# A change to a kernel

A Trainium2 kernel in raw Bass. Each change is traced through the code before it is run; then its result is given, and at the end why.

## The inputs

From the reference program:

~~~python
D_MODEL = 1024
BATCH = 1
SEQ = 512
DEPTH = 2
CHUNK = 64
Q_BLOCK = 128
A_HEADS = 8
A_HEAD_DIM = 64
A_WIDTH = A_HEADS * A_HEAD_DIM
IDX_HEADS = 8
IDX_DIM = 64
TOPK_MAX = 256
B_HEADS = 8
B_Q_LORA = 384
B_KV_LORA = 256
B_NOPE = 64
B_ROPE = 32
B_QK = B_NOPE + B_ROPE
B_V = 64
B_WIDTH = B_HEADS * B_V
ROPE_BASE = 10000.0
REL_BUCKETS = 32
REL_MAX_DIST = 128
D_FF = 2816
CONV_W = 3
EPS = 1e-6
IN_SIZES = (A_WIDTH, A_WIDTH, A_WIDTH,
            IDX_HEADS * IDX_DIM, IDX_DIM, IDX_HEADS,
            B_Q_LORA, B_KV_LORA, B_ROPE,
            D_MODEL, D_MODEL)
IN_COLS = 3 * A_WIDTH + IDX_HEADS * IDX_DIM + IDX_DIM + IDX_HEADS + B_Q_LORA + B_KV_LORA + B_ROPE + 2 * D_MODEL
DEPTH_2 = 1
HEAD_DIM = 64
DIL_PATTERNS = ((128, 1), (512, 4), (2048, 16))
DIL_BLOCK = 128
B_KV_HEADS = 2
B_GROUP = B_HEADS // B_KV_HEADS
CMP_LEN = 32
CMP_STRIDE = 16
CMP_HIDDEN = 128
SEL_BLOCK = 64
SEL_TOPN = 16
SEL_Q_CHUNK = 64
CMP_OVERLAP = (1.0, 2.0, 2.0, 2.0, 1.0)
WIN_LEN = 512
def setup_inputs(seed=0):
    out = dict(first_inputs(seed))
    for name, value in second_inputs(seed + 1).items():
        if name != "x":
            out[name + "_2"] = value
    return out
def setup_inputs(seed=0):
    import zlib
    import numpy as np
    out = dict(_drawn_inputs(seed))
    spreads = {}
    factors = {'rel_bias': 4.186,
     'norm_mix': 2.941,
     'a_q_norm': 8.0,
     'a_k_norm': 8.0,
     'b_cq_norm': 8.0,
     'b_ckv_norm': 8.0,
     'b_q_norm': 8.0,
     'b_k_norm': 8.0,
     'b_gate': 8.0,
     'conv_b': 4.359,
     'norm1_g_2': 8.0,
     'rel_bias_2': 5.532,
     'cmp_k_b1_2': 23.528,
     'cmp_v_b1_2': 64.0,
     'norm2_g_2': 4.819,
     'norm_f_g_2': 7.439}
    for name, (base, spread) in spreads.items():
        noise = np.random.default_rng([zlib.crc32(name.encode()), seed]).standard_normal(out[name].shape)
        drawn = base * np.exp(spread * noise) if base else spread * noise
        out[name] = jnp.asarray(drawn.astype(out[name].dtype))
    for name, factor in factors.items():
        out[name] = (out[name] * factor).astype(out[name].dtype)
    return out
~~~

## The kernel

This version passes the check below. Parts that the changes do not touch are left out, as marked.

~~~python
from contextlib import ExitStack
import numpy as np
import concourse.bass as bass
from concourse import mybir
F32 = mybir.dt.float32
F32R = mybir.dt.float32r
ALU = mybir.AluOpType
ACT = mybir.ActivationFunctionType
P = 128
S = 512
D = 1024
DC = D // P
LAYERS = 2
# ... lines 14 to 68 left out
W1_BLOCKS = dict(qi=32, misc=8, cq=24, ckv=16, qa=32, uqr=6, uqn=12, kn=8, fill=6, ka=32, va=32, vb=8, pad=24, merge=192,
                 out=64, up=352, down=176)
W1_TILES = sum(W1_BLOCKS.values()) // WT
W2_BLOCKS = dict(aq0=16, kc=8, vc=8, ksl=8, kw=8, bq0=8, v2=32, bq=24, aq=16, ak=24, av=32, ak3=8, out=64, up=352, down=176,
# ... lines 73 to 94 left out
def plan_first():
# ... lines 96 to 106 left out
    for part, (first, n) in enumerate(HALVES):
        t += [(("up", j), "v") for j in range(2 * first, 2 * (first + n))]
        t += [(("down", part, j), "v") for j in range(DC)]
    return t
def plan_second():
# ... lines 112 to 117 left out
    for part, (first, n) in enumerate(HALVES):
        for j in range(first, first + n):
            t += [(("gate", j), "a"), (("upp", j), "v")]
# ... lines 121 to 138 left out
MIX, FFN = 0, 1
class Norms:
    def __init__(self, sem):
# ... lines 142 to 146 left out
        self.corrected = sem("corrected")
    def wait_square(self, eng, L, which, k):
        eng.wait_ge(self.square_ready, L * 2 * DC + (which * DC + k + 1))
    def wait_added(self, eng, L, which, k):
        eng.wait_ge(self.square_added, L * 2 * (DC - 2) + (which * (DC - 2) + k))
    def wait_summed(self, eng, L, which):
        eng.wait_ge(self.square_used, L * 2 + (which + 1))
    def wait_root(self, eng, L, which):
        eng.wait_ge(self.root_ready, L * 2 + (which + 1))
    def wait_halved(self, eng, L, which):
        eng.wait_ge(self.root_halved, L * 2 + (which + 1))
# ... lines 158 to 192 left out
def two_blocks_kernel(nc, x_t, stream, w1, w2, par1, par2, consts, rows32, rows8, tables, spread, out_t, rows, scratch):
    with ExitStack() as ctx:
        def sb(name, shape, dt=F32):
            return ctx.enter_context(nc.sbuf_tensor(name, shape, dt))
        def sem(name):
            return ctx.enter_context(nc.semaphore(name))
# ... lines 199 to 208 left out
        newton = sb("newton", [P, S])
# ... lines 210 to 218 left out
        stat = [ctx.enter_context(nc.psum_tensor(f"stat{i}", [P, S], F32)) for i in range(2)]
# ... lines 220 to 234 left out
        def product(n):
            return turn[0] if n else stat[0]
# ... lines 237 to 261 left out
        bias_parts = ((stat[1], 0, HEADS, 0, 0, S), (psum[2], 0, 2 * HEADS, HEADS, WIN, S),
# ... lines 263 to 271 left out
        A = Section(sem, "one_", LAYERS, plan_first(), GROUPS_1)
        B = Section(sem, "two_", 1, plan_second(), GROUPS_2)
        norms = Norms(sem)
# ... lines 275 to 306 left out
        compressed_done = sem("compressed_done")
        compressed_copied = sem("compressed_copied")
        cmp_score = sem("cmp_score")
        cmp_masked = sem("cmp_masked")
        cmp_exp = sem("cmp_exp")
        cmp_prob = sem("cmp_prob")
        cmp_turn = sem("cmp_turn")
        cmp_taken = sem("cmp_taken")
        keys_done = sem("keys_done")
        keys_taken = sem("keys_taken")
        selected = sem("selected")
        rope_raw = sem("rope_raw")
        rope_ready = sem("rope_ready")
        row_square = sem("row_square")
        row_used = sem("row_used")
        row_root = sem("row_root")
        row_ready = sem("row_ready")
        spread_done = sem("spread_done")
        spread_taken = sem("spread_taken")
        load_spread = sem("load_spread")
        latent_ready = sem("latent_ready")
        normed = sem("normed")
        normed_hi = sem("normed_hi")
        h_ready = sem("h_ready")
# ... lines 331 to 336 stand in the diff
        conv_seed = sem("conv_seed")
        silu_done = sem("silu_done")
        hid_done = sem("hid_done")
        merged_done = sem("merged_done")
        gelu_arg = sem("gelu_arg")
        gelu_tanh = sem("gelu_tanh")
        gelu_done = sem("gelu_done")
        gates_ready = sem("gates_ready")
        waited = sem("waited")
        banks_left = sem("banks_left")
        values_done = sem("values_done")
        values_taken = sem("values_taken")
        out_ready = sem("out_ready")
        out_done = sem("out_done")
        block = ctx.enter_context(nc.Block())
        def row_slot(key):
            n = SQUARE_AT[key] % SQUARE_SLOTS
            return sq[:, n, :] if n < 3 else work[:, 5, :]
        def share(g, part):
            _, _, at, width = part
            at += g % 3 * SHARE
            if g % 3 == 2:
                return sq[:, :, :].rearrange("p c n -> p (c n)")[:, at - 2 * SHARE:at - 2 * SHARE + width]
            return work[:, :, :].rearrange("p c n -> p (c n)")[:, at:at + width]
        def score_bank(j, group):
            return psum[j][:, 0:parts_of(group)[j][3]]
        def turn_bank(j):
            return (turn + [stat[1]])[min(j, 2)]
        token_halves = (slice(0, S // 2), slice(S // 2, S))
        def block_bank(n):
            return (turn + stat)[n]
        def latent_bank(name, k):
            return (stat[1] if k % 2 == 0 else turn[1 if name == "cq" else 0])[:, :]
        def plain(eng):
            eng.sem_inc(waited, 1)
# ... lines 372 to 406 left out
        def _(pe):
# ... lines 408 to 419 left out
            def stage(sec, L, tiles, base):
                def weight(i=None, per=0, wide=1):
# ... lines 422 to 424 left out
                    if b % WT == 0:
                        value = L * tiles + (base + n + 1)
                        if i is not None:
# ... lines 428 to 437 left out
                def linear(key, rhs, nk, m=P, ready=None, signal=h_ready, after={}):
                    ps = bank(key)
                    for k in range(nk):
                        w = weight()
                        if ready is not None:
# ... lines 443 to 448 left out
                def linear_pair(keys, rhs, nk, ready=None, signal=h_ready, beside={}, used=False, tokens=slice(0, S),
                                left=None):
                    banks = [bank(key) for key in keys]
                    for k in range(nk):
                        if k in beside:
                            beside[k]()
                        for n, ps in enumerate(banks):
# ... lines 456 to 458 left out
                            if ready is not None and ps is banks[0]:
# ... lines 460 to 465 left out
                def token_major(name, lhs, nk, width=S, beside=None):
                    for k in range(nk):
                        if beside is not None and k in beside:
# ... lines 469 to 476 left out
                def norm_sum(L, which):
                    norms.wait_added(pe, L, which, DC - 2)
                    plain(pe)
                    pe.matmul(stat[which % 2][:, :], ones, newton[:, :], start=True, stop=False)
                    norms.wait_square(pe, L, which, DC - 1)
                    plain(pe)
                    pe.matmul(stat[which % 2][:, :], ones, sq[:, (DC - 1) % 3, :], start=False, stop=True)\
                      .then_inc(norms.square_used, 1)
                def row_wait(key):
                    pe.wait_ge(row_square, L * len(SQUARES) + SQUARE_AT[key] + 1)
                def latent_sums(name, n, g):
                    for k in range(n):
                        row_wait((name, k))
                        pe.matmul(stat[1][32 * g:32 * g + 32, :], cols(cst, C_BOTH + 2, 32), row_slot((name, k)),
                                  start=(k == 0), stop=(k == n - 1), skip_group_check=True).then_inc(row_used, 1)
                def head_sums(name, at, bank, first, last):
                    for c in range(4):
                        row_wait((name, c))
                        pe.matmul(stat[bank][32 * c:32 * c + 32, :], cols(cst, C_PAIR + at, 32), row_slot((name, c)),
                                  start=first, stop=last, skip_group_check=True).then_inc(row_used, 1)
                def rope_sums(name, at, first):
                    for c in range(4):
# ... lines 499 to 502 left out
                        ins = pe.matmul(stat[1][32 * c:32 * c + 32, :], cst[r, C_QUAD + at:C_QUAD + at + 32],
# ... lines 504 to 521 left out
                def attention(score, values, turned, last, beside={}, ready=None, opening=None):
# ... lines 523 to 530 left out
                    def turns(g):
                        parts = parts_of(sec.groups[g])
                        for j in range(4):
                            if (g, j) == (0, 2) and ready is not None:
# ... lines 535 to 544 left out
                    def products(g):
                        group = sec.groups[g]
                        parts, unit = parts_of(group), sum(closes(other) for other in sec.groups[:g])
                        bank = stat[0]
# ... lines 549 to 551 left out
                        opened = opens(group) and opening is not None and opening(bank, group)
# ... lines 553 to 588 left out
            with pe.Fori(0, LAYERS) as L:
# ... lines 590 to 670 left out
                def values(b):
                    def products():
# ... lines 673 to 678 left out
                        for k in range(KVLC):
                            ins = matmul(stat[b % 2][:, :], ckv(k, slice(b * P, (b + 1) * P)), value_weights[k], start=(k == 0),
# ... lines 681 to 744 left out
                for part, (first, n) in enumerate(HALVES):
                    n0 = A.tile_no(("up", 2 * first))
                    v0, at = A.release[n0][1], state["block"]
                    if part == 0:
                        linear_pair((("up", 0), ("up", 1)), h_ffn, DC, ready=L * 5 * DC + 3 * DC,
                                    beside={2: lambda: norm_sum(L, FFN)}, used=True)
                        linear_pair((("up", 2), ("up", 3)), h_ffn, DC, ready=L * 5 * DC + 4 * DC)
# ... lines 752 to 779 left out
            hidden = stat[0][:, 0:2 * P]
# ... lines 781 to 841 left out
            def last_keys(part):
                def products():
                    for k in (2 * part, 2 * part + 1):
                        ins = matmul(stat[0][:, :], weight(), h_mix(k), start=(k == 0), stop=(k == DC - 1),
# ... lines 846 to 889 left out
            for part, (first, n) in enumerate(HALVES):
                n0 = B.tile_no(("gate", first))
                v0, a0, at = B.release[n0 + 1][1] - 1, B.release[n0][1] - 1, state["block"]
                if part == 0:
                    linear_pair((("gate", 0), ("upp", 0)), h_ffn, DC, ready=LAYERS * 5 * DC + 2 * DC,
                                beside={2: lambda: norm_sum(LAYERS, FFN)}, used=True)
                    linear_pair((("gate", 1), ("upp", 1)), h_ffn, DC, ready=LAYERS * 5 * DC + 3 * DC)
# ... lines 897 to 914 left out
        def _(act):
            act.dma_start(p1[:, :], par1).then_inc(load_p1, 16)
            for dst, src in ((onehot[:, 0:2 * WIN], rows32), (tab[:, :], tables), (rowmask[:, 0:2 * WIN], rows8)):
                act.dma_start(dst, src).then_inc(load_small, 16)
            act.dma_start(spread_in, spread).then_inc(load_spread, 16)
            act.dma_start(p2[:, :], par2).then_inc(load_p2, 16)
            def load_strips(dst, t, signal):
# ... lines 922 to 925 left out
                act.dma_start(dst[:, :, :], src).then_inc(signal, 16)
            def square(L, which, k):
                if k >= 3:
                    norms.wait_added(act, L, which, max(k - 3, 1))
                act.activation(sq[:, k % 3, :], x[:, k, :], ACT.Square).then_inc(norms.square_ready, 1)
            def raw_upper(base, k, gain, dst):
                plain(act)
                act.activation(dst(k)[0], x[:, k, :], ACT.Identity, scale=gain(k))
                if k >= 2:
                    act.wait_ge(h_ready, base + (k - 1))
                    plain(act)
                act.activation(turn[k % 2][:, :], x[:, k, :], ACT.Identity, scale=gain(k)).then_inc(raw_done, 1)
            def root(L, which):
                norms.wait_summed(act, L, which)
                act.activation(rstd[:, :], stat[which % 2][:, :], ACT.Abs_reciprocal_sqrt, scale=1.0 / D, bias=eps)
                act.drain()
                act.activation(newton[:, :], rstd[:, :], ACT.Square).then_inc(norms.root_ready, 1)
                act.activation(rstd[:, :], rstd[:, :], ACT.Copy, scale=-0.5 / D).then_inc(norms.root_halved, 1)
            def load_table(function):
                act.activation(small[:, 100:101], eps, function)
            def row_square_of(L, key, src):
                n = SQUARE_AT[key]
                if n >= SQUARE_SLOTS:
                    act.wait_ge(row_used, L * len(SQUARES) + n - SQUARE_SLOTS + 1)
                act.activation(row_slot(key), src, ACT.Square, scale=WIDTHS[key[0]] ** -0.5).then_inc(row_square, 1)
            def row_root_of(L, norm, rows=P):
                n = ROW_NORMS.index(norm)
                act.wait_ge(row_used, L * len(SQUARES) + SQUARE_AT[dict(lat=("ckv", 1), qk=("ka", 3), b=("kn", 3))[norm]] + 1)
                if n >= 1:
                    act.wait_ge(row_ready, L * len(ROW_NORMS) + n)
                act.activation(rstd[0:rows, :], stat[ROW_STAT[norm]][0:rows, :], ACT.Abs_reciprocal_sqrt, scale=1.0,
# ... lines 957 to 962 stand in the diff
                        if k < DC - 1:
                            act.wait_ge(h_used, used + (k + 1))
                        else:
                            last()
                    act.wait_ge(normed, base + (k + 1))
                    act.activation(dst(k)[0], turn[k % 2][:, :], ACT.Copy).then_inc(normed_hi, 1)
                    if k in beside:
                        beside[k]()
            def p1col(L, c):
                return p1[:, bass.ds(L * PC_N + c, 1)]
            def take(sec, L, key, dst, rows=P):
                act.activation(dst, psum[sec.tile_no(key) % 4][0:rows, :], ACT.Copy).then_inc(sec.taken["a"], 1)
            def attention(sec, L, turned, beside={}):
                def take_turned(g):
                    parts = parts_of(sec.groups[g])
                    if g >= SLOTS:
                        act.wait_ge(sec.pv_done, L * sec.n + (g - SLOTS + 1))
                    for j in range(3):
                        act.wait_ge(sec.turn_done, L * 3 * sec.n + (3 * g + j + 1))
                        _, _, at, width = parts[j]
                        at, width = at + g % SLOTS * SHARE, width * (1 + (j == 2))
                        act.activation(turned[:, at:at + width], turn_bank(j)[:, 0:width], ACT.Copy)\
                           .then_inc(sec.turn_taken, 1)
                def exponentials(g):
                    for j, part in enumerate(parts_of(sec.groups[g])):
                        act.wait_ge(sec.score_taken, L * 4 * sec.n + (4 * g + j + 1))
                        c = g % 2 * 4 + j
                        act.activation(share(g, part), share(g, part), ACT.Exp, scale=-1.0, bias=negmax[:, c:c + 1],
# ... lines 991 to 1011 left out
            with act.Fori(0, LAYERS) as L:
                def take_tile(key, dst, rows=P):
                    A.wait_done(act, L, key)
                    take(A, L, key, dst, rows)
                def take_queries(c):
                    def copy():
                        A.wait_done(act, L, ("qi", c))
                        act.activation(qi[:, c, P:S], psum[A.tile_no(("qi", c)) % 4][:, P:S], ACT.Copy)\
                           .then_inc(A.taken["a"], 1)
                    return copy
                def square_and_take(key, dst):
                    A.wait_done(act, L, key)
                    row_square_of(L, key, psum[A.tile_no(key) % 4][:, :])
                    take(A, L, key, dst)
# ... lines 1026 to 1030 left out
                act.activation(misc[0:HD, 0, :], both[0:HD, :], ACT.Copy)
                act.activation(ki[HD:P, 0, :], both[HD:P, :], ACT.Copy).then_inc(A.taken["a"], 1)
                def latent_upper(name, n, dst):
                    m = ("cq", "ckv").index(name)
                    for k in range(n):
                        count = L * (QLC + KVLC) + m * QLC + k + 1
                        act.wait_ge(latent_raw, count)
                        act.activation(dst(k)[0], latent_bank(name, k), ACT.Copy).then_inc(latent_hi, 1)
# ... lines 1039 to 1052 left out
                for r in range(2):
                    A.wait_done(act, L, ("uqr", r))
                    act.activation(qr[:, r, :], psum[A.tile_no(("uqr", r)) % 4][:, :], ACT.Copy).then_inc(rope_raw, 1)
# ... lines 1056 to 1069 left out
                for b in range(QB):
                    take_tile(("va", b), va[:, b, :])
                load_strips(strips, 0, strips_in)
                def take_values(n):
                    def copies():
                        for b in (2 * n, 2 * n + 1):
                            act.wait_ge(values_done, L * QB + b + 1)
                            act.activation(vb[:, b, :], stat[b % 2][:, :], ACT.Copy).then_inc(values_taken, 1)
                    return copies
                attention(A, L, turned1, {0: take_values(0), 1: take_values(1)})
                load_table(ACT.Sigmoid)
                norm_upper(L * 3 * DC + DC, h_ffn)
                A.wait_done(act, L, ("pb", 0))
                act.activation(stat[1][:, :], psum[A.tile_no(("pb", 0)) % 4][:, :], ACT.Copy).then_inc(A.taken["a"], 1)
                for j in range(DC):
                    for g, name in ((1, "gb"), (0, "ga")):
                        A.wait_done(act, L, (name, j))
                        if j >= 2 and g == 1:
                            act.wait_ge(merged_done, L * DC + j - 1)
                        c = L * PC_N + (PC_GATE + g * DC + j)
                        act.activation(work[:, 2 * (j % 2) + g, :], psum[A.tile_no((name, j)) % 4][:, :], ACT.Sigmoid,
                                       bias=p1[:, bass.ds(c, 1)]).then_inc(A.taken["a"], 1)
                for k in range(DC):
                    A.wait_taken(act, L, ("out", k))
                    raw_upper(L * 5 * DC + 3 * DC, k, lambda k: p1col(L, PC_FFN + k), h_ffn)
# ... lines 1095 to 1100 stand in the diff
                    n0 = A.tile_no(("up", 2 * first))
                    v0 = A.release[n0][1]
                    with act.Fori(0, n // 2) as i:
                        for s in range(4):
                            act.wait_ge(A.tile_done, L * A.tiles + i * 4 + (n0 + s + 1))
                            c = L * PC_N + i * 16 + (PC_CONV + 8 * first + 4 * s)
                            act.activation(work[:, s, :], psum[(n0 + s) % 4][:, :], ACT.Identity,
                                           scale=p1[:, bass.ds(c + 2, 1)], bias=p1[:, bass.ds(c + 3, 1)])\
                               .then_inc(conv_seed, 1)
                            if s >= 2:
                                g = 2 * (s - 2) + 1
                                act.wait_ge(A.taken["v"], L * A.count["v"] + i * 4 + (v0 + g))
                                act.activation(work[:, s + 2, :], work[:, g, :], ACT.Silu).then_inc(silu_done, 1)
                        act.wait_ge(hid_done, L * FC + i * 2 + (first + 2))
                for k in range(DC):
                    A.wait_taken(act, L, ("down", 1, k))
                    raw_upper(L * 5 * DC + 5 * DC, k, lambda k: p1col(L, PC_N + PC_MIX + k), h_mix)
                    square(L + 1, MIX, k)
            act.dma_start(w1_in, w1).then_inc(load_w1, 16)
            act.dma_start(w2_in, w2).then_inc(load_w2, 16)
            root(LAYERS, MIX)
            norm_upper(LAYERS * 3 * DC, h_mix, LAYERS * 2 * (DC - 1), lambda: B.wait_done(act, 0, ("aq", 1)))
            def block_uppers(first):
                for n in range(first, first + 2):
                    act.wait_ge(blocks_raw, n + 1)
                    act.activation(blocks_hi[:, :, 32 * n:32 * n + 32],
                                   block_bank(n)[:, :].rearrange("p (k n) -> p k n", n=32), ACT.Copy).then_inc(blocks_upper, 1)
            def first_group(name, dst):
                B.wait_done(act, 0, (name,))
                ps = psum[B.tile_no((name,)) % 4]
                for half in (slice(0, HD), slice(HD, P)):
                    ins = act.activation(dst[half, 0, :], ps[0:HD, :], ACT.Copy)
# ... lines 1133 to 1139 left out
            for n in range(8):
                act.activation(w1_hi[:, n, :], w1_in[:, n, :], ACT.Copy)
# ... lines 1142 to 1144 left out
                act.activation(turn[n % 2][:, :], w1_in[:, n, :], ACT.Copy).then_inc(w1_upper, 1)
            act.wait_ge(load_w2, 16)
            act.activation(w2_hi, w2_in, ACT.Copy)
            act.wait_ge(w1_ready, 7)
            plain(act)
            act.activation(turn[0][:, 0:P + HD], w2_in, ACT.Copy).then_inc(w1_upper, 1)
# ... lines 1151 to 1155 left out
            for name, half in enumerate((slice(0, HD), slice(HD, P))):
                ins = act.activation(work[half, 0, 0:P], stat[0][half, name * P:(name + 1) * P], ACT.Copy)
            ins.then_inc(hidden_copied, 1)
            act.wait_ge(gelu_arg, 1)
            act.activation(work[:, 3, 0:P], work[:, 2, 0:P], ACT.Tanh, scale=GELU_C).then_inc(gelu_tanh, 1)
            act.wait_ge(compressed_done, 1)
            act.activation(k_cmp[:, 0, 0:64], turn[1][:, 0:64], ACT.Copy)
            act.activation(v_cmp[:, 0, 0:P], turn[1][:, 64:64 + P], ACT.Copy).then_inc(compressed_copied, 1)
            load_table(ACT.Exp)
            load_strips(strips_b, 2, strips_branch_in)
            for b in range(QB):
                act.wait_ge(cmp_masked, b + 1)
                act.activation(work[:, b, 0:2 * P], work[:, b, 0:2 * P], ACT.Exp, scale=-1.0).then_inc(cmp_exp, 1)
            for b in range(QB):
                act.wait_ge(cmp_turn, b + 1)
                act.activation(cmp_turned[:, :, b * P:(b + 1) * P],
                               block_bank(b)[:, 0:2 * P].rearrange("p (g q) -> p g q", q=P), ACT.Copy).then_inc(cmp_taken, 1)
            def take_keys():
                act.wait_ge(keys_done, 1)
                act.activation(ak[:, 3, :], stat[0][:, :], ACT.Copy).then_inc(keys_taken, 1)
                load_strips(strips, 1, strips_last_in)
            attention(B, 0, turned2, {1: take_keys})
            for k in range(DC):
                B.wait_taken(act, 0, ("out", k))
                raw_upper(LAYERS * 5 * DC + 2 * DC, k, lambda k: cols(p2, P2_N2 + k), h_ffn)
# ... lines 1181 to 1186 stand in the diff
            for part, (first, n) in enumerate(HALVES):
                n0 = B.tile_no(("gate", first))
                with act.Fori(0, n // 2) as i:
                    for s in (0, 2):
                        act.wait_ge(B.tile_done, i * 4 + (n0 + s + 1))
                        act.activation(work[:, s, :], psum[(n0 + s) % 4][:, :], ACT.Silu).then_inc(B.taken["a"], 1)
                    act.wait_ge(hid_done, i * 2 + (LAYERS * FC + first + 2))
            for k in range(DC):
                B.wait_taken(act, 0, ("down", 1, k))
                square(LAYERS + 1, MIX, k)
            root(LAYERS + 1, MIX)
        @block.vector
        def _(dve):
            def took(ins, sec):
                ins.then_inc(sec.taken["v"], 1)
            def tile(sec, L, key):
                sec.wait_done(dve, L, key)
                return psum[sec.tile_no(key) % 4]
            def split(src, dst):
                dve.tensor_copy(dst[0], src)
                dve.drain()
                return dve.tensor_tensor(dst[1], src, dst[0].bitcast(F32), ALU.subtract)
            def inverse_root(L, which):
                ps = stat[which % 2][:, :]
                norms.wait_root(dve, L, which)
                plain(dve)
                dve.scalar_tensor_tensor(out=ps, in0=ps, scalar=D * EPS, in1=newton[:, :], op0=ALU.add, op1=ALU.mult)
                dve.drain()
                norms.wait_halved(dve, L, which)
                plain(dve)
                dve.scalar_tensor_tensor(out=ps, in0=ps, scalar=-3.0 * D, in1=rstd[:, :], op0=ALU.add, op1=ALU.mult)\
                   .then_inc(norms.corrected, 1)
                dve.drain()
                return ps
            def row_inverse_root(L, norm, rows=P):
                t, both = stat[ROW_STAT[norm]][0:rows, :], rows_both[0:rows, :]
                dve.wait_ge(row_root, L * len(ROW_NORMS) + ROW_NORMS.index(norm) + 1)
                plain(dve)
                dve.scalar_tensor_tensor(out=t, in0=t, scalar=EPS, in1=newton[0:rows, :], op0=ALU.add, op1=ALU.mult)
# ... lines 1226 to 1238 left out
            def apply_rows(L, key, dst, src, gain):
                factor = spread_wait(L, key)
                dve.scalar_tensor_tensor(out=dst, in0=src, scalar=gain, in1=factor, op0=ALU.mult, op1=ALU.mult)\
                   .then_inc(spread_taken, 1)
            def add_square(L, which, k, total=None):
                if k < 1 or k == DC - 1:
                    return
                norms.wait_square(dve, L, which, k)
                total = stat[1 - which][:, :] if total is None else total
                dve.tensor_tensor(newton[:, :] if k == DC - 2 else total, sq[:, 0, :] if k == 1 else total,
                                  sq[:, k % 3, :], ALU.add).then_inc(norms.square_added, 1)
                dve.drain()
            def raw_lower(count, k, dst):
                hi, lo = dst(k)
                dve.wait_ge(raw_done, count + (k + 1))
                plain(dve)
                dve.tensor_tensor(lo, turn[k % 2][:, :], hi.bitcast(F32), ALU.subtract).then_inc(h_ready, 1)
            def residual(sec, L, key, norm=None, raw=None, left=False):
                for j in range(DC + 1):
                    early = norm and not raw and j == DC - 1
                    if early:
                        add_square(norm[0], norm[1], j - 1)
                    if j < DC:
                        took(dve.tensor_tensor(x[:, j, :], tile(sec, L, key(j))[:, :], x[:, j, :], ALU.add), sec)
                    if left and j == DC - 1:
                        dve.drain()
                        dve.sem_inc(banks_left, 1)
                    if raw and j >= 1:
                        raw_lower(raw[0], j - 1, raw[1])
                    if norm and j >= 1 and not early:
                        add_square(norm[0], norm[1], j - 1)
            def scale_pair(sec, L, keys, scale):
                for key in keys:
# ... lines 1272 to 1278 stand in the diff
                            dve.drain()
                        dve.scalar_tensor_tensor(out=turn[k % 2][:, :], in0=x[:, k, :], scalar=gain(k), in1=scale,
                                                 op0=ALU.mult, op1=ALU.mult).then_inc(normed, 1)
                    if k >= 1:
                        hi, lo = dst(k - 1)
# ... lines 1284 to 1291 stand in the diff
                    group = sec.groups[g]
                    for j in (2 * size, 2 * size + 1):
                        part = parts_of(group)[j]
                        first = j < 2 and group[0] + str(group[2]) != "a0"
                        dve.wait_ge(sec.score_odd if j % 2 else sec.score_even, L * 2 * sec.n + (2 * g + 2 - first))
                        if g >= 3:
                            dve.wait_ge(sec.turn_done, L * 3 * sec.n + (3 * (g - 3) + 3))
                        c = g % 2 * 4 + j
                        plain(dve)
                        dve.tensor_tensor_reduce(share(g, part), score_bank(j, group), bias(group, part), 1.0, 3e38,
                                                 ALU.add, ALU.min, negmax[:, c:c + 1]).then_inc(sec.score_taken, 1)
                def inverse(g, size):
                    c, at = g % 2 * 4 + 2 * size, g % 4 * 4 + 2 * size
                    dve.wait_ge(sec.exp_done, L * 4 * sec.n + (4 * g + 2 * size + 2))
                    plain(dve)
                    dve.reciprocal(rinv[:, at:at + 2], rsum[:, c:c + 2]).then_inc(sec.inverse_ready, 1)
                    dve.drain()
                for i in range(sec.n + LAG_PV + 1):
                    beside(i)
                    g = i - LAG_PV - 1
                    if g >= 0 and closes(sec.groups[g]):
                        kind, h, _ = sec.groups[g]
                        dve.wait_ge(sec.pv_done, L * sec.n + (g + 1))
                        split(stat[0][:, :], target(kind, h // 2)).then_inc(sec.pv_taken, 1)
                    if 1 <= i <= sec.n:
# ... lines 1317 to 1326 left out
            for k in range(DC):
                add_square(0, MIX, k, newton[:, :])
# ... lines 1329 to 1350 left out
            with dve.Fori(0, LAYERS) as L:
                scale = inverse_root(L, MIX)
                norm_input(L * 3 * DC, lambda k: p1col(L, PC_MIX + k), scale, h_mix, lambda kept: None,
# ... lines 1354 to 1393 left out
                def latent_input(name, n, column, dst):
                    m, factor = ("cq", "ckv").index(name), spread_wait(L, name)
                    for k in range(n + 1):
# ... lines 1397 to 1406 left out
                        if k >= 1:
                            hi, lo = dst(k - 1)
# ... lines 1409 to 1414 left out
                def rotate(dst, tmp, turned):
                    took(dve.tensor_tensor(dst, tile(A, L, turned)[:, :], sin, ALU.mult), A)
                    dve.drain()
                    dve.tensor_tensor(dst, dst, tmp, ALU.add).then_inc(rope_ready, 1)
# ... lines 1419 to 1440 left out
                def apply_two(keys, count):
                    for name, c in keys:
                        dst = buffers[name][:, c, :]
                        apply_rows(L, (name, c), dst, kr_all[:, 0, :] if name == "kr" else dst, p1col(L, gains[name]))
# ... lines 1445 to 1457 left out
                def bias1(group, part):
                    (kind, h, _), (e, b, _, _) = group, part
                    return maskb[:, (QB - 1 - b) * P:S] if kind == "b" else strips[:, h + e, (QB - 1 - b) * P:S]
                dve.wait_ge(maskb_ready, L * 2 + 2)
                plain(dve)
                attention(A, L, bias1, lambda kind, c: (y_a if kind == "a" else y_b)(c), rest)
                dve.tensor_copy(stat[0][:, :], mix_rstd[:, 0, :])
                dve.drain()
                norm_input(L * 3 * DC + DC, lambda k: p1col(L, PC_MIX + k), stat[0][:, :], h_ffn)
                for j in range(DC):
                    A.wait_taken(dve, L, ("gb", j))
                    if j == 0:
                        dve.tensor_tensor(work[:, 5, :], stat[1][:, :], work[:, 1, :], ALU.mult)
                    else:
                        took(dve.tensor_tensor(work[:, 5, :], tile(A, L, ("pb", j))[:, :], work[:, 2 * (j % 2) + 1, :],
                                               ALU.mult), A)
                    A.wait_taken(dve, L, ("ga", j))
                    took(dve.tensor_tensor(work[:, 4, :], tile(A, L, ("pa", j))[:, :], work[:, 2 * (j % 2), :],
                                           ALU.mult), A)
                    dve.drain()
                    dve.tensor_tensor(work[:, 4, :], work[:, 4, :], work[:, 5, :], ALU.add)
                    dve.drain()
                    split(work[:, 4, :], merged(j)).then_inc(merged_done, 1)
                    dve.drain()
# ... lines 1482 to 1488 stand in the diff
                        def gated(s):
                            dve.wait_ge(silu_done, L * FC + i * 2 + (first + s + 1))
                            t = product(s)[:, :].unsqueeze(1)
                            dve.tensor_tensor(t, t, work[:, 4 + s:5 + s, :], ALU.mult)
                            dve.drain()
                            split(t, [arena_r[:, bass.ds(i * 2 + (h + s), 1), :] for h in hid]).then_inc(hid_done, 1)
                        for s in range(4):
                            dve.wait_ge(conv_seed, L * 2 * FC + i * 4 + (2 * first + s + 1))
                            ps = psum[(n0 + s) % 4]
                            c = L * PC_N + i * 16 + (PC_CONV + 8 * first + 4 * s)
                            dve.scalar_tensor_tensor(out=work[:, s, 1:S], in0=ps[:, 0:S - 1],
                                                     scalar=p1[:, bass.ds(c + 1, 1)], in1=work[:, s, 1:S],
                                                     op0=ALU.mult, op1=ALU.add)
                            dve.drain()
                            t = work[:, s, :]
                            if s % 2 == 0:
                                t = product(s // 2)
                                dve.tensor_copy(t[:, 0:2], work[:, s, 0:2])
                            took(dve.scalar_tensor_tensor(out=t[:, 2:S], in0=ps[:, 0:S - 2],
                                                          scalar=p1[:, bass.ds(c, 1)], in1=work[:, s, 2:S],
                                                          op0=ALU.mult, op1=ALU.add), A)
                            if s == 2:
                                gated(0)
                        dve.drain()
# ... lines 1513 to 1516 left out
            def scale_queries(scale):
                for c in range(2):
                    ps = tile(B, 0, ("aq", c))[:, :]
                    took(dve.scalar_tensor_tensor(out=aq[:, c, :], in0=ps, scalar=-HD ** -0.5, in1=scale, op0=ALU.mult,
                                                  op1=ALU.mult), B)
            scale = inverse_root(LAYERS, MIX)
            norm_input(LAYERS * 3 * DC, lambda k: cols(p1, LAYERS * PC_N + k), scale, h_mix, scale_queries, pair_at=DC)
# ... lines 1524 to 1543 left out
            def second_group(n, name, dst):
                ps = tile(B, 0, (name,))
                dve.tensor_copy(dst[lower, 1, :], ps[upper, :])
                dve.wait_ge(keys_copied, n + 1)
                plain(dve)
                took(dve.tensor_copy(dst[upper, 1, :], ps[upper, :]), B)
            def scaled_queries(name, dst, first, last):
                for c in range(first, last):
                    took(dve.tensor_scalar(dst[:, c, :], tile(B, 0, (name, c))[:, :], -HD ** -0.5, None, ALU.mult), B)
# ... lines 1553 to 1622 left out
            mask_compared(0)
            mask_compared(1)
            norm_compared(0)
            scaled_queries("aq", aq, 3, 4)
            mask_compared(2)
            norm_compared(1)
            mask_compared(3)
            norm_compared(2)
            norm_compared(3)
            for c in range(3):
                took(dve.tensor_copy(ak[:, c, :], tile(B, 0, ("ak", c))[:, :]), B)
            for b in range(QB):
                took(dve.tensor_copy(av[:, b, :], tile(B, 0, ("av", b))[:, :]), B)
            def bias2(group, part):
                (kind, h, _), (e, b, _, _) = group, part
                return (strips if kind == "A" else strips_b)[:, h + e, (QB - 1 - b) * P:S]
            def strips_landed(i):
                if i == 0:
                    dve.wait_ge(strips_branch_in, 16)
                if B.groups[min(i, B.n - 1)][0] == "A":
                    dve.wait_ge(strips_last_in, 16)
            dve.wait_ge(cmp_turn, QB)
            plain(dve)
            attention(B, 0, bias2, lambda kind, c: y_2(c + (4 if kind == "A" else 0)), strips_landed)
# ... lines 1647 to 1653 stand in the diff
                with dve.Fori(0, n // 2) as i:
                    for s in (1, 3):
                        dve.wait_ge(B.tile_done, i * 4 + (n0 + s + 1))
                        dve.wait_ge(B.taken["a"], i * 2 + (a0 + s // 2 + 1))
                        t = product(s // 2)[:, :].unsqueeze(1)
                        took(dve.tensor_tensor(t, psum[(n0 + s) % 4][:, :].unsqueeze(1), work[:, s - 1:s, :], ALU.mult), B)
                        dve.drain()
                        split(t, [arena_r[:, bass.ds(i * 2 + (h + s // 2), 1), :] for h in hid]).then_inc(hid_done, 1)
                residual(B, 0, lambda j: ("down", part, j), (LAYERS + 1, MIX) if part == 1 else None)
            dve.drain()
            last = inverse_root(LAYERS + 1, MIX)
            for k in range(DC):
                dve.scalar_tensor_tensor(out=arena[:, k, :], in0=x[:, k, :], scalar=cols(p2, P2_NF + k),
                                         in1=last, op0=ALU.mult, op1=ALU.mult)\
                   .then_inc(out_ready, 1)
        @block.gpsimd
        def _(pool):
            whole, values = (WT, P), (WT // 4, V2)
            def blocks_of(tile, used):
                n, width = used
                space = WT * P // n if used == values else P
                return tile.rearrange("p (w c) -> p w c", c=space)[:, 0:n, 0:width]
            def split_upper(number, s, arrived, begun=None, used=whole):
                pool.wait_ge(landed[s], arrived)
                pool.wait_ge(weights_begun, (number if begun is None else begun) + 1)
# ... lines 1679 to 1711 left out
            def normalise(sec, L, g, gate):
                for j, part in enumerate(parts_of(sec.groups[g])):
                    pool.wait_ge(sec.inverse_ready, L * 2 * sec.n + (2 * g + j // 2 + 1))
                    plain(pool)
                    scale, c = gate(part[0], part[1]), g % 4 * 4 + j
                    pool.tensor_scalar(share(g, part), share(g, part), rinv[:, c:c + 1], scale, ALU.mult, ALU.mult)\
# ... lines 1718 to 1762 left out
            for g in range(B.n):
# ... lines 1764 to 1771 left out
                def gate(e, b):
# ... lines 1773 to 1777 left out
                normalise(B, 0, g, (lambda e, b: 1.0) if kind == "A" else gate)
# ... lines 1779 to 1862 left out
def _ffn(first, second, down):
    out = []
    for at, n in HALVES:
        c = slice(at * P, (at + n) * P)
        pair = [_blocks(w[:, c]).reshape(n, DC, 1, P, P) for w in (first, second)]
        out += [np.concatenate(pair, axis=2).reshape(-1, P, P), _paired(_blocks(down[c]), n)]
# ... lines 1869 to 1877 left out
def _stream(a):
    parts = []
    for l in range(LAYERS):
# ... lines 1881 to 1895 left out
        up = a["w_up"][l]
        parts += [_paired(_blocks(a["w_out"][l]), DC)] + _ffn(up[:, :FF], up[:, FF:], a["w_down"][l])
# ... lines 1898 to 1911 left out
def _parameters(a):
    p = np.zeros((P, LAYERS, PC_N), np.float32)
    for l in range(LAYERS):
# ... lines 1915 to 1920 left out
        for gain, plain, turned in ((a["b_q_norm"][l], PC_BQ, PC_BQR), (a["b_k_norm"][l], PC_BK, PC_BKR)):
            q[:, plain], q[:, turned] = np.tile(gain[:HD], 2), np.tile(gain[HD:], 4)
# ... lines 1923 to 1962 left out
~~~

## The check

Each version is built for the chip and then run in the instruction-level simulator with its race detector on. The run must end, and the outputs must be finite and agree with the reference within bounds. A version can fail by a data race, a semaphore race, a deadlock, NaN or inf, wrong values, a read of memory that it has not written, or a refusal by the build. The simulator fills memory that was never written with NaN and refuses most reads of bytes that still belong to an earlier tile.

## Change 1, to the kernel above

~~~diff
--- before.py
+++ after.py
@@ -331,6 +331,7 @@
         h_used = sem("h_used")
         raw_done = sem("raw_done")
         scaled = sem("scaled")
+        scale_kept = sem("scale_kept")
         load_first = sem("load_first")
         weights_hi = sem("weights_hi")
         weights_split = sem("weights_split")
@@ -957,6 +958,9 @@
                                bias=eps[0:rows])
                 act.drain()
                 act.activation(newton[0:rows, :], rstd[0:rows, :], ACT.Square).then_inc(row_root, 1)
+            def keep_scale(L, which):
+                act.wait_ge(norms.corrected, L * 2 + (which + 1))
+                act.activation(newton[:, :], stat[which % 2][:, :], ACT.Copy).then_inc(scale_kept, 1)
             def norm_upper(base, dst, used=None, last=None, beside={}):
                 for k in range(DC):
                     if used is not None:
@@ -1095,6 +1099,7 @@
                     square(L, FFN, k)
                 root(L, FFN)
                 load_table(ACT.Silu)
+                keep_scale(L, FFN)
                 norm_upper(L * 3 * DC + 2 * DC, h_ffn, L * 2 * (DC - 1) + DC - 1, lambda: A.wait_done(act, L, ("up", 1)))
                 act.wait_ge(scaled, L * 2 + 2)
                 for part, (first, n) in enumerate(HALVES):
@@ -1181,6 +1186,7 @@
                 square(LAYERS, FFN, k)
             root(LAYERS, FFN)
             load_table(ACT.Silu)
+            keep_scale(LAYERS, FFN)
             norm_upper(LAYERS * 3 * DC + DC, h_ffn, LAYERS * 2 * (DC - 1) + DC - 1,
                        lambda: B.wait_done(act, 0, ("upp", 0)))
             act.wait_ge(scaled, LAYERS * 2 + 2)
@@ -1272,7 +1278,7 @@
                     ps = tile(sec, L, key)[:, :]
                     plain(dve)
                     dve.tensor_tensor(ps, ps, scale, ALU.mult).then_inc(scaled, 1)
-            def norm_input(base, gain, scale, dst, pair=None, keep=newton[:, :], pair_at=3):
+            def norm_input(base, gain, scale, dst, pair=None, keep=newton[:, :], pair_at=3, kept=None):
                 for k in range(DC + 1):
                     if k < DC:
                         if k >= 2:
@@ -1284,8 +1290,12 @@
                         dve.wait_ge(normed_hi, base + k)
                         dve.tensor_tensor(lo, turn[(k - 1) % 2][:, :], hi.bitcast(F32), ALU.subtract).then_inc(h_ready, 1)
                     if k == pair_at and pair is not None:
-                        dve.tensor_copy(keep, scale)
-                        dve.drain()
+                        if kept is None:
+                            dve.tensor_copy(keep, scale)
+                            dve.drain()
+                        else:
+                            dve.wait_ge(scale_kept, kept)
+                            plain(dve)
                         pair(keep)
             def attention(sec, L, bias, target, beside):
                 def masked(g, size):
@@ -1482,7 +1492,7 @@
                 residual(A, L, lambda j: ("out", j), (L, FFN), (L * 2 * DC + DC, h_ffn))
                 scale = inverse_root(L, FFN)
                 norm_input(L * 3 * DC + 2 * DC, lambda k: p1col(L, PC_FFN + k), scale, h_ffn,
-                           lambda kept: scale_pair(A, L, (("up", 0), ("up", 1)), kept))
+                           lambda kept: scale_pair(A, L, (("up", 0), ("up", 1)), kept), kept=L + 1)
                 for part, (first, n) in enumerate(HALVES):
                     n0 = A.tile_no(("up", 2 * first))
                     with dve.Fori(0, n // 2) as i:
@@ -1647,7 +1657,7 @@
             residual(B, 0, lambda j: ("out", j), (LAYERS, FFN), (LAYERS * 2 * DC + DC, h_ffn))
             scale = inverse_root(LAYERS, FFN)
             norm_input(LAYERS * 3 * DC + DC, lambda k: cols(p2, P2_N2 + k), scale, h_ffn,
-                       lambda kept: scale_pair(B, 0, (("gate", 0), ("upp", 0)), kept))
+                       lambda kept: scale_pair(B, 0, (("gate", 0), ("upp", 0)), kept), kept=LAYERS + 1)
             for part, (first, n) in enumerate(HALVES):
                 n0 = B.tile_no(("gate", first))
                 a0 = B.release[n0][1] - 1
~~~

### Trace

1. The hunks in order.
- Line 334: new semaphore `scale_kept`.
- Line 961: new ScalarE helper `keep_scale(L, which)`; waits on `norms.corrected`, reads PSUM `stat[which % 2]`, writes SBUF `newton`, increments `scale_kept` by 1.
- Line 1102: `keep_scale(L, FFN)` inside the ScalarE layer loop, between `load_table(ACT.Silu)` and `norm_upper`; bank `stat[1]`.
- Line 1189: `keep_scale(LAYERS, FFN)` at the same place in the second block.
- Line 1281: `norm_input` gains `kept=None`.
- Line 1293: with `kept` given, `dve.tensor_copy(keep, scale)` and `dve.drain()` are replaced by `dve.wait_ge(scale_kept, kept)` and `plain(dve)`.
- Lines 1495 and 1660: the two FFN calls pass `kept=L + 1` and `kept=LAYERS + 1`. The MIX calls keep the old path.

2. Counts on `norms.corrected`. The only printed increment is on the second `scalar_tensor_tensor` of `inverse_root`. VectorE calls it as (0, MIX), (0, FFN), (1, MIX), (1, FFN), (2, MIX), (2, FFN), (3, MIX), giving values 1 to 7. `keep_scale` waits for `L * 2 + 2`: 2 for L = 0, 4 for L = 1, 6 for L = LAYERS = 2. Each is the FFN call of that layer. Can a later increment satisfy the wait in its place? Value 3 needs `root(1, MIX)` on ScalarE, which lies after `keep_scale(0, FFN)` in that stream. So the copy starts only once the final scale is in `stat[1]`.

3. Counts on `scale_kept`. Increments: 1 at L = 0, 2 at L = 1, 3 in the second block. Waits: `L + 1` = 1, 2, then `LAYERS + 1` = 3. There is one producer and one increment per wait, so each wait names one copy.

4. Deadlock. ScalarE runs `root(L, FFN)`, which posts `root_ready` and `root_halved`, then blocks on `corrected`. VectorE's `inverse_root` needs only `wait_root` and `wait_halved`, both posted earlier, so `corrected` arrives. VectorE waits on `scale_kept` at k = `pair_at` = 3, after `dve.wait_ge(normed_hi, base + k)`. ScalarE issues the copy ahead of `norm_upper`, and the copy depends on nothing VectorE does after `inverse_root`. No cycle forms.

5. Legality. The copy reads fp32 PSUM of shape [128, 512] and writes fp32 SBUF of the same shape with `ACT.Copy`; ScalarE may read PSUM. `scale_pair` still has one PSUM input, `ps`, and one SBUF input, `newton`. One semaphore is added against the 256 on the core, of which some are reserved; `Section` and part of the list are left out, so the total cannot be formed. No memory is added.

6. The write of `newton` against earlier accesses. Last readers: the TensorE matmul in `norm_sum`, which precedes the matmul carrying `square_used`, awaited by `norms.wait_summed(act, L, which)`; and the first `scalar_tensor_tensor` of `inverse_root` with `in1=newton[:, :]`, followed by `dve.drain()` before the instruction that increments `corrected`. The previous writer is ScalarE's own `ACT.Square` in `root`, complete at `root_ready`, which VectorE awaits before `corrected`. All three are closed by the wait in `keep_scale`.

7. The read of `newton` and later writes. `scale_pair` reads it after `dve.wait_ge(scale_kept, kept)`, and the increment rides on the copy itself, so the data is there. The later printed writers are VectorE's `add_square` at k = DC - 2 and ScalarE's next `root`, which comes after `act.wait_ge(scaled, L * 2 + 2)`. Those orders are not touched by the diff. The removed `dve.drain()` served the read of `keep` after VectorE's own copy; the semaphore wait now fills that role.

8. Later writers of `stat[1]` against the new ScalarE read. VectorE passes the `scale_kept` wait before any later instruction of its own. TensorE's later uses of `stat[1]` are partly left out, but they come after FFN tiles that depend on `norm_upper` and `h_ready`, downstream of the copy. Nothing printed overwrites the bank early.

9. Concurrent readers of `stat[1]`. `inverse_root` returns `ps = stat[which % 2][:, :]`, so `scale` is `stat[1]` for FFN. After `.then_inc(norms.corrected, 1)` and `dve.drain()`, VectorE enters `norm_input` at k = 0:
`dve.scalar_tensor_tensor(out=turn[k % 2][:, :], in0=x[:, k, :], scalar=gain(k), in1=scale, ...)`.
This reads all 128 partitions of the bank `stat[1]`, with no wait in front of it. At k = 1 the same instruction is issued again, still with no wait; the first wait, `normed_hi >= base + 1`, comes after it.
On ScalarE the same increment of `corrected` releases `act.activation(newton[:, :], stat[which % 2][:, :], ACT.Copy)`, also over all 128 partitions of that bank.
Does any line order the copy with the reads at k = 0 and k = 1? The copy waits only on `corrected`, not on `normed`. VectorE's wait on `scale_kept` stands at k = 3, after four of these reads have been issued. The reads at k = 2 and later follow `normed_hi`, which ScalarE posts from copies issued after `keep_scale`; the reads at k = 0 and k = 1 have no such link. Both engines are let go by the completion of one instruction, so the accesses start almost together whenever ScalarE is already waiting.

10. Is read against read a fault here? The Trainium skill, "PSUM — Partial Sum Buffer", states that two engines on the same bank and quadrant at once raise `PSUM_COLLISION`, and that this includes a ScalarE read paired with a VectorE read, with the readers mostly getting wrong data. It advises guarding by bank and quadrant rather than by address. In the version before the change ScalarE's read of `stat[1]` in `root` is followed by `act.drain()` before `root_ready`, and only VectorE touched the bank during `norm_input`; the old copy ran on VectorE itself. The change puts a second engine on the bank in that window.

11. Trips. L = 0: `corrected` reaches 2, ScalarE copies `stat[1]` while VectorE reads it for `turn[0]` and `turn[1]`. L = 1 at value 4 and the second block at value 6 repeat the pattern. The first occurrence is the FFN norm of layer 0.

12. Weighing. Counts agree, no cycle exists, operands are legal, and `newton` is ordered on both sides, so values would be right if the bank allowed two readers. The one open pair is the ScalarE read and the VectorE reads of `stat[1]` at k = 0 and k = 1, unordered by semaphores on every schedule. Whether the detector treats two reads of a bank as a conflict the Trainium skill does not say, which leaves room for a pass. The forecast is a PSUM bank conflict on `stat[1]` in the first layer's FFN norm.

Verdict before the run: it fails with a data race (chance of passing: 22 in 100).

### Result

The version failed with a data race.

~~~text
PsumBankConflict: PSUM bank conflict (core 0): DVE READ(stat1) and the earlier Activation READ(stat1) both use PSUM bank 7, partitions 0-31, and nothing orders them: the earlier instruction is Activation instruction #306 and engine DVE is only synchronized with Activation instructions through #304.
Prior Instruction I-12377 : ACT Activation wait:S[corrected]>=R[Activation_tmp_12368] out=[dt.float32@newton_set:[[512, 128], [1, 512]]] in=[dt.float32@stat1_set:[[512, 128], [1, 512]], 0, 1, 0] func=ActivationFunctionType.Copy  update:S[scale_kept]++1
Current Instruction I-15084 : DVE TensorScalarPtr out=[dt.float32@turned0_set:[[512, 128], [1, 512]]] in=[dt.float32@x_set:[[4096, 128], [1, 512]], dt.float32@p1_set:R[DVE_tmp_15089][[446, 128], [1, 1]], dt.float32@stat1_set:[[512, 128], [1, 512]]] op0=AluOpType.mult reverse0=False op1=AluOpType.mult reverse1=False apply_transpose=False is_tensor_scalar_addr=False is_scalar_tensor_tensor=True is_tensor_tensor_scan=False negate_second_output=False  update:S[normed]++1
~~~

## Trying a fix

Step 9 found it: the `ACT.Copy` into `newton` (Activation #306, waiting on `corrected`) and the `normed` instruction of DVE both read `stat1`, bank 7. DVE is synchronized only through #304. Moving the `scale_kept` wait ahead of k = 0 orders every such read, for both FFN calls.

~~~diff
--- before.py
+++ after.py
@@ -1280,4 +1280,7 @@
                     dve.tensor_tensor(ps, ps, scale, ALU.mult).then_inc(scaled, 1)
             def norm_input(base, gain, scale, dst, pair=None, keep=newton[:, :], pair_at=3, kept=None):
+                if kept is not None:
+                    dve.wait_ge(scale_kept, kept)
+                    plain(dve)
                 for k in range(DC + 1):
                     if k < DC:
@@ -1294,7 +1297,4 @@
                             dve.tensor_copy(keep, scale)
                             dve.drain()
-                        else:
-                            dve.wait_ge(scale_kept, kept)
-                            plain(dve)
                         pair(keep)
             def attention(sec, L, bias, target, beside):
~~~

The copy finishes before VectorE's first read of `stat[1]` in `norm_input`, and `corrected` already orders it after the writes of `inverse_root`. Counts stay 1, 2 and 3. The earlier wait closes no cycle, because ScalarE issues the copy before `norm_upper` and needs only `corrected`. `scale_pair` still reads `newton` after the wait. The remaining risk is a left-out user of `stat[1]` or `newton`, which looks small because VectorE held both through this window before. Chance of passing: 90 in 100.

The patched version passed the check.

The pass confirms that the unordered pair is gone and that the earlier wait closes no cycle; the patched version was not run on a chip. The patch cures the fault in both FFN calls and keeps the copy on ScalarE. It gives up the overlap of that copy with VectorE's first `norm_input` instructions, of which those at k = 0 and k = 1 were the unordered ones.

## Why change 1 failed

The rule is in the Trainium skill, "PSUM — Partial Sum Buffer": two engines on one bank and quadrant at once collide, read against read included. By that page a chip would raise `PSUM_COLLISION` and the readers could get wrong data wherever the accesses overlap (not run). Before the change `dve.tensor_copy(keep, scale)` kept this read on VectorE, and VectorE's wait for `root_ready` protected ScalarE's read in `root`.

The trace in hindsight. Step 9 decided it, and step 10 supplied the rule. Two sentences are too wide. Step 8's "before any later instruction of its own" holds in the failing version only for VectorE's later writes of `stat[1]`, since four reads of the bank precede that wait, as step 9 says. In the patched version the wait precedes those reads too. Step 7's list of later printed writers of `newton` leaves out `row_root_of`, the next `keep_scale` and the `dve.tensor_copy(keep, scale)` of the second block's MIX `norm_input`. The result settles the doubt of step 12: the detector counts two reads of one bank by different engines as a conflict. The message gives the wait value only as a register, so step 11's layer 0 is likely but not named. Step 8 rested on left-out TensorE lines, and the semaphore total of step 5 on left-out declarations; the patched version keeps `scale_kept` and passes, so the check found no fault in either.

To carry over. When a read of a PSUM tile moves from one engine to another in raw Bass, list every access to that bank and quadrant by other engines between the wait that releases the moved read and the wait on its completion. Reads count too, and a wait placed only before the consumer of the copy can leave earlier ones unordered.
